# A change to a kernel

A Trainium2 kernel in Tile. Each change is traced through the code before it is run; then its result is given, and at the end why.

## The inputs

From the reference program:

~~~python
D_MODEL = 1024
BATCH = 1
SEQ = 1024
DEPTH = 1
DEC_BATCH = 8
DEC_SEQ = 1
PAST_LEN = 8192
PAGE_SIZE = 128
R_HEADS = 8
R_HEAD_DIM = 64
R_WIDTH = R_HEADS * R_HEAD_DIM
W_LORA = 64
A_LORA = 64
G_LORA = 128
R_GN_EPS = 64e-5
M_HEADS = 4
M_HEAD_DIM = 128
M_WIDTH = M_HEADS * M_HEAD_DIM
CONV_W = 4
MLSTM_CHUNK = 64
M_GN_EPS = 1e-5
D_FF = 4 * D_MODEL
RMS_EPS = 1e-6
R_SHIFT_COLS = 3 * R_WIDTH + W_LORA + A_LORA + G_LORA
M_COLS = 3 * M_WIDTH + 2 * M_HEADS
GATE_COLS = 2 * D_MODEL
IN_COLS = R_SHIFT_COLS + M_COLS + GATE_COLS
F32 = jnp.float32
kernel_name = 'rwkv7_mlstm_gated_hybrid_step'
_first_inputs = setup_inputs
_narrow_inputs = setup_inputs
~~~

The reference program's inputs, by name, type and shape:

~~~text
x_prompt: float32 [1, 1024, 1024]
x_sample: float32 [8, 1, 1024]
state_rwkv_shift: float32 [1, 8, 1024]
state_rwkv_wkv: float32 [1, 8, 8, 64, 64]
state_mlstm_C: float32 [1, 8, 4, 128, 128]
state_mlstm_n: float32 [1, 8, 4, 128]
state_mlstm_m: float32 [1, 8, 4]
state_mlstm_conv: float32 [1, 8, 3, 512]
norm_mix_g: float32 [1, 1024]
w_in: float32 [1, 1024, 5384]
r_mu: float32 [1, 1792]
r_w0: float32 [1, 512]
r_w2: float32 [1, 64, 512]
r_a0: float32 [1, 512]
r_a2: float32 [1, 64, 512]
r_g2: float32 [1, 128, 512]
r_kk: float32 [1, 512]
r_ka: float32 [1, 512]
r_rk: float32 [1, 8, 64]
r_gn_w: float32 [1, 512]
r_gn_b: float32 [1, 512]
r_up: float32 [1, 512, 1024]
m_conv_w: float32 [1, 4, 512]
m_conv_b: float32 [1, 512]
m_wq: float32 [1, 4, 128, 128]
m_wk: float32 [1, 4, 128, 128]
m_i_b: float32 [1, 4]
m_f_b: float32 [1, 4]
m_gn_w: float32 [1, 512]
m_skip: float32 [1, 512]
m_up: float32 [1, 512, 1024]
gate_b: float32 [1, 2048]
w_out: float32 [1, 1024, 1024]
norm_ffn_g: float32 [1, 1024]
ffn_w1: float32 [1, 1024, 4096]
ffn_w2: float32 [1, 4096, 1024]
norm_final_g: float32 [1024]
~~~

## The kernel

This version passes the check below. Parts that the changes do not touch are left out, as marked.

~~~python
import math
from contextlib import ExitStack
import concourse.bass as bass
import concourse.tile as tile
from concourse import mybir
from concourse._compat import with_exitstack
F32 = mybir.dt.float32
F32R = mybir.dt.float32r
AF = mybir.ActivationFunctionType
ALU = mybir.AluOpType
PSUM = bass.MemoryType.PSUM
DRAM = bass.MemoryType.DRAM
D = 1024
T = 1024
NS = 8
NT = T + NS
NX = NT + NS
KD = D // 128
FF = 4 * D
RH, RD = 8, 64
MH, MD = 4, 128
C = 64
NB = 4
BT = NB * C
GN = 344
GROUPS = [(0, 344), (344, 688), (688, 1032)]
RGROUPS = [(0, 344), (344, 688), (688, 1040)]
KAPPA = math.exp(-0.5)
RMS_EPS = 1e-6
R_GN_EPS = 64e-5
M_GN_EPS = 1e-5
PCOLS = {}
# ... lines 33 to 38 left out
NPAR = _off
CCOLS = {}
# ... lines 41 to 45 left out
NCON = _off
# ... lines 47 to 49 left out
    def put(name, a):
        c[: a.shape[0], CCOLS[name] : CCOLS[name] + a.shape[1]] = a
# ... lines 52 to 68 left out
def hybrid_step(ctx: ExitStack, tc: tile.TileContext, I: dict, O: dict):
    nc = tc.nc
    V, S, G, PE = nc.vector, nc.scalar, nc.gpsimd, nc.tensor
    dma = nc.sync.dma_start
    cp = ctx.enter_context(tc.tile_pool(name="cp", bufs=1))
    xp = ctx.enter_context(tc.tile_pool(name="xp", bufs=1))
    wp = ctx.enter_context(tc.tile_pool(name="wp", bufs=2))
    gp = ctx.enter_context(tc.tile_pool(name="gp", bufs=6))
    ps = ctx.enter_context(tc.tile_pool(name="ps", bufs=1, space=PSUM))
    dp = ctx.enter_context(tc.tile_pool(name="dp", bufs=1, space=DRAM))
    con = cp.tile([128, NCON], F32, name="con")
    par = cp.tile([128, NPAR], F32, name="par")
    bias = cp.tile([128, 8], F32, name="bias")
    par2 = cp.tile([128, 18], F32, name="par2")
    xo = cp.tile([128, KD, 9], F32, name="xo")
    d_gate = dp.tile([16, 128, NT], F32, name="d_gate")
    d_yr = dp.tile([4, 128, NT], F32, name="d_yr")
    d_sp = dp.tile([6, NS, 512], F32, name="d_sp")
    d_sy = dp.tile([NS, 512], F32, name="d_sy")
    def P(name, i=0, rows=slice(0, 128)):
        c0 = PCOLS[name] + i
        return par[rows, c0 : c0 + 1]
    def K(name, w, rows=slice(0, 128)):
        c0 = CCOLS[name]
        return con[rows, c0 : c0 + w]
    ident = K("id", 128)
    def mm(out, lhsT, rhs, start, stop):
        PE.matmul(out, lhsT, rhs, start=start, stop=stop)
    def tt(out, a, b, op):
        V.tensor_tensor(out, a, b, op)
    def stt(out, a, s, b, op0, op1):
        V.scalar_tensor_tensor(out, a, s, b, op0, op1)
    def act(out, in_, f, **kw):
        S.activation(out, in_, f, **kw)
    MUL, ADD, SUB, MAX, MIN = ALU.mult, ALU.add, ALU.subtract, ALU.max, ALU.min
    def bank(tag, name, bufs):
        return ps.tile([128, 512], F32, name=name, tag=tag, bufs=bufs)
    def bmain():
        return bank("mm", "psm", 2)
    def bb():
        return bank("b", "psb", 3)
    def bs():
        return bank("s", "pss", 2)
    def by():
        return bank("y", "psy", 1)
    def gst(name, dt=F32):
        return gp.tile([128, 360], dt, name=name, tag="gst")
    dma(par[:], I["par"])
    for i, v in enumerate([RMS_EPS, R_GN_EPS, M_GN_EPS, 1.0, 10.0 * math.log(2.0)]):
        G.memset(bias[:, i : i + 1], v)
    B_RMS, B_RGN, B_MGN, B_ONE, B_KK = (bias[:, i : i + 1] for i in range(5))
    def wload(src):
        raw = wp.tile([128, KD, 128], F32, name="wraw", tag="wraw")
        dma(raw[:], src)
        return raw
    def wsplit(raw):
        hi = wp.tile([128, KD, 128], F32R, name="whi", tag="whi")
        lo = wp.tile([128, KD, 128], F32R, name="wlo", tag="wlo")
        act(hi[:], raw[:], AF.Copy)
        tt(lo[:], raw[:], hi[:].bitcast(F32), SUB)
        return hi, lo
    def mm3(pt, n, w, ks, acts, c0, first=True, last=True):
        hi, lo = w
        for i, (k, a) in enumerate(zip(ks, acts)):
            xh, xl = a
            f, l = first and i == 0, last and i == len(ks) - 1
            mm(pt[:, :n], hi[:, k, :], xh[:, c0 : c0 + n], f, False)
            mm(pt[:, :n], hi[:, k, :], xl[:, c0 : c0 + n], False, False)
            mm(pt[:, :n], lo[:, k, :], xh[:, c0 : c0 + n], False, l)
    rctx = ExitStack()
    rp = rctx.enter_context(tc.tile_pool(name="rp", bufs=1))
    def R(shape, name, tag=None, bufs=1, dt=F32):
        return rp.tile(shape, dt, name=name, tag=tag or name, bufs=bufs)
    xtags = ["v", "v", "xm", "gt", "so", "vf", "sgf", "rw1"]
    xr = []
    for k in range(KD):
        b = 2 if xtags[k] == "v" else 1
        xr.append(R([128, NX], f"xr{k}", tag=xtags[k], bufs=b))
    for g, (c0, c1) in enumerate(RGROUPS):
        for k in range(KD):
            dma(xr[k][:, c0:c1], I["xT"][:, k, c0:c1])
        if g == 0:
            dma(con[:], I["con"])
    xa = []
    for k in range(KD):
        xh = xp.tile([128, NX], F32R, name=f"xh{k}", tag=f"x{2 * k}")
        xl = xp.tile([128, NX], F32R, name=f"xl{k}", tag=f"x{2 * k + 1}")
        xa.append((xh, xl))
    def rms_rstd(src, n, alloc):
        pt = bb()
        for k in range(KD):
            sq = alloc("sq")
            act(sq[:, :n], src(k), AF.Square)
            mm(pt[:, :n], K("ones", 128), sq[:, :n], k == 0, k == KD - 1)
        rs = alloc("rs")
        act(rs[:, :n], pt[:, :n], AF.Ln, scale=1.0 / D, bias=B_RMS)
        act(rs[:, :n], rs[:, :n], AF.Exp, scale=-0.5)
        return rs
    for g, (c0, c1) in enumerate(GROUPS):
        n = c1 - c0
        rs = rms_rstd(lambda k: xr[k][:, c0:c1], n, gst)
# ... lines 170 to 185 left out
        def f(g, pt):
            c0, c1 = RGROUPS[g]
            n = min(c1, NT) - c0
            m1 = carry.pop(g, None)
            if m1 is None:
                m1 = gst("m1")
                G.memset(m1[:, 0:1], 0.0)
            npr = min(c1, T) - c0
            act(m1[:, 1:npr + 1], pt[:, 0:npr], AF.Copy, scale=mu)
            if g < 2:
                nx = gst("m1")
                G.tensor_copy(nx[:, 0:1], m1[:, npr:npr + 1])
                carry[g + 1] = nx
            else:
                act(m1[:, npr : npr + NS], pt[:, NT - c0 : NX - c0], AF.Copy, scale=mu)
            stt(dst[:, c0 : c0 + n], pt[:, :n], omu, m1[:, 0:n], MUL, ADD)
        return f
    def evac_copy(dst, off=0):
        def f(g, pt):
            c0, c1 = GROUPS[g]
            act(dst[:, off + c0 : off + c1], pt[:, : c1 - c0], AF.Copy)
        return f
    def evac_gate(ti):
        def f(g, pt):
            c0, c1 = GROUPS[g]
            t = gst("gt")
            act(t[:, : c1 - c0], pt[:, : c1 - c0], AF.Identity, bias=P("gateb", ti))
            dma(d_gate[ti, :, c0:c1], t[:, : c1 - c0])
        return f
    def emit_jobs(js):
        n = len(js)
        raws, ws = {}, {}
        def load(i):
            if i < n and i not in raws:
                raws[i] = js[i]["load"]() if "load" in js[i] else wload(js[i]["src"])
        def split(i):
            if i < n and i not in ws:
                load(i)
                ws[i] = js[i]["split"](raws[i]) if "split" in js[i] else wsplit(raws[i])
# ... lines 225 to 227 left out
        for i, j in enumerate(js):
            load(i + 2)
            split(i + 1)
            w = ws.pop(i)
            raws.pop(i)
            j["run"](w)
            for f in j.get("after", ()):
                f()
    def proj(src, groups, evac, after=(), **kw):
        def run(w):
            for g, (c0, c1) in enumerate(groups):
                pt = bmain()
                mm3(pt, c1 - c0, w, range(KD), xa, c0)
                evac(g, pt)
        return dict(src=src, run=run, after=list(after), **kw)
    lw = R([128, NT], "lw")
    sxg = R([128, NT], "sxg")
    spk = R([128, 6, 4, NS], "spk")
    syb = R([128, 4, NS], "syb")
    sgg = R([128, 4, NS], "sgg")
    S_st = {}
    def lora_post():
        act(lw[0:64, :], lw[0:64, :], AF.Tanh)
        act(sxg[:], sxg[:], AF.Sigmoid)
    rt, kt_, vt_ = {}, {}, {}
    uv = {}
    lwt = {}
    sga = {}
    def rwkv_alloc(hp):
        rt[hp] = R([128, NT], "r", bufs=1)
        kt_[hp] = R([128, NT], "k", bufs=1)
        vt_[hp] = R([128, NT], "v", bufs=2)
    def rwkv_pre(hp):
        lwa = R([128, 128], "lwa", bufs=2)
        lwg = R([128, 128], "lwg", bufs=2)
        dma(lwa[:], I["lora"][hp])
        dma(lwg[:], I["rg2"][hp])
        lwt[hp] = lwg
        sg = R([128, NT], "sgf")
        a = R([128, NT], "af")
        for c0, c1 in GROUPS:
            for h, dst, nm in ((0, sg, "w0"), (1, a, "a0")):
                hr = slice(64 * h, 64 * h + 64)
                pw = bb()
                mm(pw[:, : c1 - c0], lwa[hr, :], lw[hr, c0:c1], True, True)
                act(dst[:, c0:c1], pw[:, : c1 - c0], AF.Identity, bias=P(nm, hp))
        act(sg[:], sg[:], AF.Sigmoid)
        act(a[:], a[:], AF.Sigmoid)
        sga[hp] = (sg, a)
    def rwkv_block(hp, q):
        r, k, v = rt[hp], kt_[hp], vt_[hp]
        t0 = q * BT
        n = BT + (NS if q == 3 else 0)
        cs = slice(t0, t0 + n)
        W = BT + NS
        if q == 0:
            st = R([128, 64], "S", bufs=2)
            G.memset(st[:], 0.0)
            S_st[hp] = st
            u0 = R([128, NB, 2, 64], "uv", bufs=2)
            uv[hp, 0] = u0
        lwg = lwt[hp]
        sg, a = sga[hp][0][:, cs], sga[hp][1][:, cs]
        sq = R([128, W], "sqq")
        act(sq[:, :n], k[:, cs], AF.Square, scale=P("kk", hp))
        pk = bb()
        mm(pk[:, :n], K("ones64", 128), sq[:, :n], True, True)
        rn = R([128, W], "rnq")
# ... lines 296 to 298 left out
        kk = rn
        stt(kk[:, :n], k[:, cs], P("kk", hp), rn[:, :n], MUL, MUL)
        k2 = R([128, W], "k2q")
        V.tensor_scalar(k2[:, :n], a, P("ka", hp), par2[:, 14 + hp : 15 + hp], MUL, ADD)
        tt(k2[:, :n], k2[:, :n], k[:, cs], MUL)
        nk = R([128, W], "nkq")
        stt(nk[:, :n], kk[:, :n], -1.0, a, MUL, MUL)
        rk = R([128, W], "sqq")
        stt(rk[:, :n], r[:, cs], P("rk", hp), k2[:, :n], MUL, MUL)
        pk2 = bb()
        mm(pk2[:, :n], K("ones64", 128), rk[:, :n], True, True)
        yb = R([128, W], "ybq", bufs=2)
        tt(yb[:, :n], v[:, cs], pk2[:, :n], MUL)
        if q == 3:
            e = slice(BT, BT + NS)
            act(spk[:, 0, hp, :], sg[:, e], AF.Exp, scale=-KAPPA)
            for i, src in enumerate([kk[:, e], nk[:, e], k2[:, e], r[:, T:NT], v[:, T:NT]]):
                G.tensor_copy(spk[:, i + 1, hp, :], src)
            G.tensor_copy(syb[:, hp, :], yb[:, e])
        c = R([128, BT], "cq")
        V.tensor_tensor_scan(c[:], K("rst", BT), sg[:, :BT], 0.0, MUL, ADD)
        c3 = c[:].rearrange("p (j t) -> p j t", j=NB)
        e1 = R([128, NB, 65], "e1q")
# ... lines 322 to 324 left out
        e2 = c3
        ecl = R([128, NB], "ecl", bufs=2)
        G.tensor_copy(ecl[:], e1[:, :, 64])
        def v3(x):
            return x.rearrange("p (j t) -> p j t", j=NB)
        ar = R([128, NB, 2, 64], "ar", bufs=2)
        tt(ar[:, :, 0, :], v3(kk[:, :BT]), e1[:, :, 0:64], MUL)
        tt(ar[:, :, 1, :], v3(r[:, t0 : t0 + BT]), e1[:, :, 1:65], MUL)
        bk = R([128, NB, 2, 64], "bk")
        for h, (sb, sk) in ((0, (1, 0)), (1, (0, 1))):
            hr = slice(64 * h, 64 * h + 64)
            tt(bk[hr, :, sb, :], v3(nk[hr, :BT]), e2[hr], MUL)
            tt(bk[hr, :, sk, :], v3(k2[hr, :BT]), e2[hr], MUL)
        gt = R([128, NB, 2, 128], "gt")
        for h in (0, 1):
            hr = slice(64 * h, 64 * h + 64)
            pg = bb()
            pg3 = pg[:].rearrange("p (j c) -> p j c", j=NB)
            for j in range(NB):
                mm(pg3[:, j, :], bk[hr, j, :, :], ar[hr, j, :, :], True, True)
            tt(gt[:, :, h, :], pg3, K("mG", 128).unsqueeze(1).to_broadcast([128, NB, 128]), MUL)
        bkd = R([128, NB, 2, 64], "bkd")
        tt(bkd[:].rearrange("p j s t -> p j (s t)"), bk[:].rearrange("p j s t -> p j (s t)"),
           e1[:, :, 64:65].to_broadcast([128, NB, 128]), MUL)
        bkt = R([128, NB, 128], "bkt", bufs=2)
        pt = bb()
        for j in range(NB):
            PE.transpose(pt[:, 128 * j : 128 * j + 128], bkd[:, j].rearrange("p s t -> p (s t)"), ident)
        act(bkt[:].rearrange("p j c -> p (j c)"), pt[:], AF.Copy)
        u = uv[hp, q]
        if q < 3:
            un = R([128, NB, 2, 64], "uv", bufs=2)
            uv[hp, q + 1] = un
        pv = bb()
        for j in range(NB):
            if t0 + 64 * j + 128 <= T:
                PE.transpose(pv[:, 128 * j : 128 * j + 128], v[:, t0 + 64 * j : t0 + 64 * j + 128], ident)
            else:
                PE.transpose(pv[0:64, 128 * j : 128 * j + 128], v[:, t0 + 64 * j : t0 + 64 * j + 64], ident)
        pv3 = pv[:].rearrange("p (j c) -> p j c", j=NB)
        act(u[0:64, :, 0, :], pv3[0:64, :, 0:64], AF.Copy)
# ... lines 366 to 368 left out
        if q == 0:
            pz = bb()
            mm(pz[64:128, 0:64], v[64:128, 0:64], K("i64", 64, slice(64, 128)), True, True)
            act(u[64:128, 0, 1, :], pz[64:128, 0:64], AF.Copy)
        tm = R([128, NB, 64], "tm")
        zt = R([128, NB, 64], "zt")
        yt = R([128, NB, 64], "yt")
        z6 = R([128, NB, 64], "z6", bufs=2)
        def bc(name):
            return K(name, 64).unsqueeze(1).to_broadcast([128, NB, 64])
        for h in (0, 1):
            hr = slice(64 - 64 * h, 128 - 64 * h)
            tt(zt[hr], gt[hr, :, h, 0:64], K("m1", 64, hr).unsqueeze(1).to_broadcast([64, NB, 64]), MUL)
        tt(zt[:], zt[:], bc("i64"), ADD)
        V.transpose(tm[:], zt[:])
        for m in (2, 4, 8, 16, 32):
            py = bb()
            py3 = py[:, 0:BT].rearrange("p (j c) -> p j c", j=NB)
            for j in range(NB):
                for h in (0, 1):
                    hr = slice(64 - 64 * h, 128 - 64 * h)
                    mm(py3[hr, j, :], gt[hr, j, h, 0:64], tm[hr, j, :], True, True)
            tt(yt[:], py3, bc(f"l{m}"), MUL)
            pq = bb()
            pq3 = pq[:, 0:BT].rearrange("p (j c) -> p j c", j=NB)
            for j in range(NB):
                for h in (0, 1):
                    hr = slice(64 - 64 * h, 128 - 64 * h)
                    if m < 32:
                        mm(pq3[hr, j, :], zt[hr, j, :], yt[hr, j, :], True, True)
                    else:
                        mm(pq3[hr, j, :], yt[hr, j, :], zt[hr, j, :], True, True)
            if m < 32:
                tt(tm[:], tm[:], pq3, ADD)
                V.transpose(zt[:], tm[:])
            else:
                tt(z6[:], zt[:], pq3, ADD)
        pyy = by()
        yy = pyy[:, 0:BT].rearrange("p (j c) -> p j c", j=NB)
        s0 = S_st[hp]
        for j in range(NB):
            p3 = bs()
            for h in (0, 1):
                hr, ho = slice(64 * h, 64 * h + 64), slice(64 - 64 * h, 128 - 64 * h)
                mm(p3[ho, 0:64], ar[hr, j, 0, :], s0[hr, :], True, False)
            for h in (0, 1):
                hr, ho = slice(64 * h, 64 * h + 64), slice(64 - 64 * h, 128 - 64 * h)
                mm(p3[ho, 0:64], gt[hr, j, h, 0:64], u[hr, j, h, :], False, True)
            xs = R([128, 64], "xs", bufs=2)
            V.tensor_copy(xs[:], p3[:, 0:64])
            for h in (0, 1):
                ho = slice(64 - 64 * h, 128 - 64 * h)
                mm(p3[ho, 64:128], z6[ho, j, :], xs[ho, :], True, True)
            V.tensor_copy(u[64:128, j, 0, :], p3[64:128, 64:128])
            act(u[0:64, j, 1, :], p3[0:64, 64:128], AF.Copy)
            for h in (0, 1):
                hr = slice(64 * h, 64 * h + 64)
                mm(p3[hr, 128:192], bkt[:, j, hr], u[:, j, h, :], True, True)
            s1 = R([128, 64], "S", bufs=2)
            stt(s1[:], s0[:], ecl[:, j : j + 1], p3[:, 128:192], MUL, ADD)
            for h in (0, 1):
                hr = slice(64 * h, 64 * h + 64)
                mm(yy[hr, j, :], s0[hr, :], ar[hr, j, 1, :], True, False)
            for h in (0, 1):
                hr = slice(64 * h, 64 * h + 64)
                mm(yy[hr, j, :], u[:, j, h, :], gt[:, j, h, 64:128], False, True)
            s0 = s1
        S_st[hp] = s0
        y = R([128, BT], "yq")
        act(y[:], pyy[:, 0:BT], AF.Copy)
        pm = bb()
        mm(pm[:, 0:BT], K("ones64", 128), y[:], True, True)
        stt(y[:], pm[:, 0:BT], -1.0 / RD, y[:], MUL, ADD)
        y2 = R([128, BT], "y2q")
        act(y2[:], y[:], AF.Square)
        pvv = bb()
        mm(pvv[:, 0:BT], K("ones64", 128), y2[:], True, True)
        act(y2[:], pvv[:, 0:BT], AF.Ln, scale=1.0 / RD, bias=B_RGN)
        act(y2[:], y2[:], AF.Exp, scale=-0.5)
        tt(y[:], y[:], y2[:], MUL)
        V.tensor_scalar(y[:], y[:], P("gnw", hp), P("gnb", hp), MUL, ADD)
        tt(y[:], y[:], yb[:, 0:BT], ADD)
        pgg = bb()
        mm(pgg[:, :n], lwg[:], sxg[:, cs], True, True)
        tt(v[:, t0 : t0 + BT], y[:], pgg[:, 0:BT], MUL)
        if q == 3:
            act(sgg[:, hp, :], pgg[:, BT : BT + NS], AF.Copy)
            dma(d_yr[hp, :, 0:T], v[:, 0:T])
            dma(O["pwkv"][hp], s0[:])
    def rwkv_samples():
        for i in range(6):
            tr = R([NS, 512], "str", tag="smp")
            pt = bb()
            for hp in range(4):
                PE.transpose(pt[0:NS, 128 * hp : 128 * hp + 128], spk[:, i, hp, :], ident)
            V.tensor_copy(tr[:], pt[0:NS, 0:512])
            dma(d_sp[i], tr[:])
        sv = R([128, 5, 64], "sv")
        vv = R([128, 32], "vv")
        yv = R([128, 32], "yv")
        sk = R([128, 8], "sk")
        kview = d_sp[0:5].rearrange("i b (h k) -> (b h) i k", h=RH)
        vview = d_sp[5].rearrange("b (h w v) -> (b h) w v", h=RH, w=2)
        for w in (0, 1):
            pr = slice(64 * w, 64 * w + 64)
            dma(sv[pr], kview)
            dma(vv[pr], vview[:, w, :])
        def bk_(i):
            return sv[:, i, :].unsqueeze(1).to_broadcast([128, 8, 64])
        for p in range(4):
            s8 = R([128, 8, 64], "s8", tag="bk")
            t8 = R([128, 8, 64], "t8", tag="bkd")
            for w in (0, 1):
                dma(s8[64 * w : 64 * w + 64], I["s_wkv"][:, 32 * w + 8 * p : 32 * w + 8 * p + 8, :])
# ... lines 483 to 490 left out
                dma(O["swkv"][:, 32 * w + 8 * p : 32 * w + 8 * p + 8, :], s8[64 * w : 64 * w + 64])
            tt(t8[:], s8[:], bk_(4), MUL)
            V.tensor_reduce(yv[:, 8 * p : 8 * p + 8], t8[:], mybir.AxisListType.X, ADD)
        yview = d_sy[:].rearrange("b (h w v) -> (b h) w v", h=RH, w=2)
        for w in (0, 1):
            dma(yview[:, w, :], yv[64 * w : 64 * w + 64, :])
        yt_ = R([NS, 512], "yts", tag="smp")
        dma(yt_[:], d_sy[:])
        pt = bb()
        for hp in range(4):
            PE.transpose(pt[:, NS * hp : NS * hp + NS], yt_[:, 128 * hp : 128 * hp + 128], ident[0:NS, 0:NS])
        y = R([128, 4, NS], "ys")
        y2 = R([128, 4, NS], "ys2")
        n = 4 * NS
        def f2(x):
            return x.rearrange("p h b -> p (h b)")
        V.tensor_copy(f2(y[:]), pt[:, 0:n])
        pm = bb()
        mm(pm[:, 0:n], K("ones64", 128), f2(y[:]), True, True)
        stt(f2(y[:]), pm[:, 0:n], -1.0 / RD, f2(y[:]), MUL, ADD)
        tt(y2[:], y[:], y[:], MUL)
        pv = bb()
        mm(pv[:, 0:n], K("ones64", 128), f2(y2[:]), True, True)
        act(f2(y2[:]), pv[:, 0:n], AF.Ln, scale=1.0 / RD, bias=B_RGN)
# ... lines 515 to 521 left out
        for hp in range(4):
            dma(d_yr[hp, :, T:NT], y[:, hp, :])
    NH = 512
# ... lines 525 to 532 left out
    MA, MB = slice(0, 4), slice(32, 36)
    MC, MD_ = slice(64, 68), slice(96, 100)
    def mgate_load():
        raw = R([128, KD, 8], "wraw8")
        dma(raw[:], I["wg"])
        return raw
    def mgate_split(raw):
        hi = wp.tile([128, KD, 128], F32R, name="whi", tag="whi")
        lo = wp.tile([128, KD, 128], F32R, name="wlo", tag="wlo")
        G.memset(hi[:].bitcast(F32), 0.0)
        G.memset(lo[:].bitcast(F32), 0.0)
        for i in (0, 1):
            act(hi[:, :, 32 * i : 32 * i + 4], raw[:, :, 4 * i : 4 * i + 4], AF.Copy)
            tt(lo[:, :, 32 * i : 32 * i + 4], raw[:, :, 4 * i : 4 * i + 4], hi[:, :, 32 * i : 32 * i + 4].bitcast(F32), SUB)
        return hi, lo
    def mgate_evac(g, pt):
        c0, c1 = GROUPS[g]
        if g == 0:
            mst["rw1"] = R([128, NT], "rw1")
            mst["rows"] = R([128, T], "rows")
        act(mst["rw1"][MA, c0:c1], pt[MA, : c1 - c0], AF.Identity, bias=P("ib", 0, MA))
        act(mst["rw1"][MB, c0:c1], pt[MB, : c1 - c0], AF.Identity, bias=P("fb", 0, MB))
    def mrows():
        rw, ro = mst["rw1"], mst["rows"]
        li, lf, b, m = rw[MA], rw[MB], rw[MC], rw[MD_]
        tmp = R([128, NT], "mtmp", tag="af")
        ta = tmp[MB]
        act(ta, lf, AF.Abs)
        act(ta, ta, AF.Exp, scale=-1.0)
        act(ta, ta, AF.Ln, bias=B_ONE[MB])
        stt(lf, lf, 0.0, ta, MIN, SUB)
        G.memset(ro[:], 0.0)
        V.tensor_tensor_scan(m[:, 0:T], lf[:, 0:T], li[:, 0:T], 0.0, ADD, MAX)
        for j in range(8):
            cs = slice(128 * j, 128 * j + 128)
            V.tensor_tensor_scan(b[:, cs], K("ones", 128, MB), lf[:, cs], 0.0, MUL, ADD)
        tt(ro[MA], li[:, 0:T], b[:, 0:T], SUB)
        tt(ro[MD_], b[:, 0:T], m[:, 0:T], SUB)
        V.tensor_scalar_mul(ro[MC], m[:, 0:T], -1.0)
        mp = R([128, 8], "mp")
        G.memset(mp[:], 0.0)
        V.tensor_copy(mp[MD_, 1:8], m[:, 127 : T - 128 : 128])
        tt(ro[MB].rearrange("p (j t) -> p j t", j=8), ro[MD_].rearrange("p (j t) -> p j t", j=8),
           mp[MD_].unsqueeze(2).to_broadcast([4, 8, 128]), ADD)
        dma(O["pm"], m[:, T - 1 : T])
        for hf in (0, 1):
            pt = bb()
            for j in range(4):
                PE.transpose(pt[:, 128 * j : 128 * j + 128], ro[:, 512 * hf + 128 * j : 512 * hf + 128 * j + 128], ident)
            p3 = pt[:].rearrange("p (j c) -> p j c", j=4)
            js = slice(4 * hf, 4 * hf + 4)
            V.tensor_copy(gu[:, js, :], p3[:, :, 0:4])
            act(gw[:, js, :], p3[:, :, 32:36], AF.Exp)
            act(ge[:, js, :], p3[:, :, 64:68], AF.Exp)
        pt = bb()
        for h in range(4):
            mm(pt[:, 8 * h : 8 * h + 8], ident[:, 32 + h : 33 + h].to_broadcast([128, 128]), ro[:, 127::128], True, True)
        act(gg[:].rearrange("p h j -> p (h j)"), pt[:, 0:32], AF.Exp)
        sm = R([128, 4, NS], "sm")
        G.memset(sm[:], 0.0)
        m0 = R([128, NS], "m0")
        dma(m0[MB, :], I["m0"])
        lis, lfs = li[:, T:NT], lf[:, T:NT]
        g0, mn = sm[MB, 3, :], sm[MD_, 3, :]
        tt(g0, lfs, m0[MB, :], ADD)
        tt(mn, g0, lis, MAX)
        dma(O["sm"], mn)
        sx = R([128, NS], "sx")
        G.memset(sx[:], 0.0)
        tt(sx[MA, :], lis, mn, SUB)
        tt(sx[MB, :], g0, mn, SUB)
        V.tensor_scalar_mul(sx[MC, :], mn, -1.0)
        act(sx[:], sx[:], AF.Exp)
        pt = bb()
        for i in range(3):
            for h in range(4):
                c = 32 * i + h
                mm(pt[:, 32 * i + 8 * h : 32 * i + 8 * h + 8], ident[:, c : c + 1].to_broadcast([128, 128]), sx[:], True, True)
        V.tensor_copy(smb[:].rearrange("p i h b -> p (i h b)"), pt[:, 0:96])
    def mlstm_alloc(h):
        xm = R([128, 3 + NT], "xm")
        so = R([128, NT], "so")
        vf = R([128, NT], "vf")
        xs = R([128, 4, NS], "xcs", bufs=2)
        wqk = R([128, 2, 128], "wqk", bufs=2)
        G.memset(xm[:, 0:3], 0.0)
        dma(xs[:, 0:3, :], I["conv0"][h])
        dma(wqk[:], I["wqk"][h])
        mst[h] = dict(xm=xm, so=so, vf=vf, xs=xs, wqk=wqk)
    def mlstm_head(h):
        d = mst[h]
        xm, so, vf, xs, wqk = d["xm"], d["so"], d["vf"], d["xs"], d["wqk"]
        rw, ro = mst["rw1"], mst["rows"]
        xc = R([128, NT], "xc", tag="gt")
        cw = [P("cw", 4 * j + h) for j in range(4)]
        G.tensor_copy(xs[:, 3, :], xm[:, 3 + T : 3 + NT])
        V.tensor_scalar(xc[:, 0:T], xm[:, 0:T], cw[0], P("cb", h), MUL, ADD)
        V.tensor_scalar(xc[:, T:NT], xs[:, 0, :], cw[0], P("cb", h), MUL, ADD)
        for j in (1, 2, 3):
            stt(xc[:, 0:T], xm[:, j : j + T], cw[j], xc[:, 0:T], MUL, ADD)
            stt(xc[:, T:NT], xs[:, j, :], cw[j], xc[:, T:NT], MUL, ADD)
        dma(O["pconv"][h], xm[:, T : T + 3])
        dma(O["sconv"][h], xs[:, 1:4, :])
        sl = R([128, NT], "sl", tag="sgf")
        act(sl[:], xc[:], AF.Sigmoid)
        act(so[:], so[:], AF.Sigmoid)
        tt(xc[:], xc[:], sl[:], MUL)
        sx = R([128, NT], "skx", tag="sgf")
        act(sx[:], xc[:], AF.Copy, scale=P("mskip", h))
        ym = R([128, NT], f"ym{h}", tag=["r", "k", "lw", "sxg"][h])
        ymt[h] = ym
        cn = R([128, 129], "cn", bufs=2)
        G.memset(cn[:], 0.0)
        qs = MD ** -0.5
        for hf in (0, 1):
            c0 = NH * hf
            cs = slice(c0, c0 + NH)
            q = R([128, NH], "mq", tag="ar", bufs=2)
            k = R([128, NH], "mk", tag="ar", bufs=2)
            for i, dst, sc in ((0, q, qs), (1, k, 1.0)):
                pt = bb()
                mm(pt[:], wqk[:, i, :], xc[:, cs], True, True)
                act(dst[:], pt[:], AF.Copy, scale=sc)
            win = R([128, 4, 128], "win", tag="uv", bufs=2)
            pe_ = bb()
            mm(pe_[:], ident[:, 96 + h : 97 + h].to_broadcast([128, 128]), ro[:, cs], True, True)
            for j in range(4):
                stt(win[:, j, :], pe_[:, 128 * j : 128 * j + 128], gu[:, 4 * hf + j, h : h + 1], K("cm", 128), ADD, ADD)
# ... lines 661 to 665 left out
            tt(kt[:], pt[:].rearrange("p (j c) -> p j c", j=4), win[:, :, 127:128].to_broadcast([128, 4, 128]), MUL)
            vt = R([128, 4, 129], "mvt", tag="bkt", bufs=2)
            pt = bb()
            for j in range(4):
                PE.transpose(pt[:, 128 * j : 128 * j + 128], vf[:, c0 + 128 * j : c0 + 128 * j + 128], ident)
            act(vt[:, :, 0:128], pt[:].rearrange("p (j c) -> p j c", j=4), AF.Copy)
            G.memset(vt[:, :, 128:129], 1.0)
            pt = bb()
            for j in range(4):
                js = slice(128 * j, 128 * j + 128)
                mm(pt[:, js], k[:, js], q[:, js], True, True)
            tt(win[:].rearrange("p j c -> p (j c)"), pt[:], win[:].rearrange("p j c -> p (j c)"), MUL)
            num = R([128, 4, 129], "num", tag="uv", bufs=2)
            for j in range(4):
                jj = 4 * hf + j
                pb = bs()
                mm(pb[:, 0:129], q[:, 128 * j : 128 * j + 128], cn[:], True, True)
                ib = R([128, 129], "ib", bufs=2)
                act(ib[:], pb[:, 0:129], AF.Copy, scale=gw[:, jj, h : h + 1])
                pa = bs()
                mm(pa[:, 0:129], win[:, j, :], vt[:, j, :], True, True)
                tt(num[:, j, :], pa[:, 0:129], ib[:], ADD)
                pc = by()
                mm(pc[:, 0:129], kt[:, j, :], vt[:, j, :], True, True)
                c1 = R([128, 129], "cn", bufs=2)
                stt(c1[:], cn[:], gg[:, h, jj : jj + 1], pc[:, 0:129], MUL, ADD)
# ... lines 692 to 711 left out
            for j in range(4):
                PE.transpose(pt[:, 128 * j : 128 * j + 128], num[:, j, 0:128], ident)
            stt(ym[:, cs], pt[:], P("mgnw", h), sx[:, cs], MUL, ADD)
            tt(ym[:, cs], ym[:, cs], so[:, cs], MUL)
        dma(O["pC"][h], cn[:, 0:128])
        dma(O["pn"][h], cn[:, 128:129])
        wi, ws, em = (smb[:, i, h, :] for i in range(3))
        C0 = R([128, NS, 128], "smp", tag="smp")
        n0 = R([128, NS], "n0")
        dma(C0[:], I["C0"][h])
        dma(n0[:], I["n0"][h])
        pt = bs()
        mm(pt[:, 0:8], wqk[:, 0, :], xc[:, T:NT], True, True)
        mm(pt[:, 8:16], wqk[:, 1, :], xc[:, T:NT], True, True)
        qq = R([128, NS], "qq")
        kk = R([128, NS], "kq")
        act(qq[:], pt[:, 0:8], AF.Copy, scale=qs)
        tt(kk[:], pt[:, 8:16], wi, MUL)
        pt = bs()
        PE.transpose(pt[0:NS, 0:128], kk[:], ident)
        PE.transpose(pt[0:NS, 128:256], vf[:, T:NT], ident)
        kv = R([NS, 256], "kvt", tag="cq")
        V.tensor_copy(kv[:], pt[0:NS, 0:256])
        vb = R([NS, NS, 128], "vb", tag="af")
        tt(vb[:], kv[:, 128:256].unsqueeze(1).to_broadcast([NS, NS, 128]),
           ident[0:NS, 0:NS].unsqueeze(2).to_broadcast([NS, NS, 128]), MUL)
        tt(C0[:], C0[:], ws.unsqueeze(2).to_broadcast([128, NS, 128]), MUL)
        for i in (0, 1):
            pt = bb()
            mm(pt[:], kv[:, 0:128], vb[:, 4 * i : 4 * i + 4, :].rearrange("p b e -> p (b e)"), True, True)
            tt(C0[:, 4 * i : 4 * i + 4, :].rearrange("p b e -> p (b e)"), C0[:, 4 * i : 4 * i + 4, :].rearrange("p b e -> p (b e)"), pt[:], ADD)
        tt(n0[:], n0[:], ws, MUL)
# ... lines 744 to 747 left out
        tt(nq[:], n0[:], qq[:], MUL)
        pt = bs()
        for b in range(NS):
            mm(pt[:, b : b + 1], C0[:, b, :], qq[:, b : b + 1], True, True)
# ... lines 752 to 768 left out
        tt(ym[:, T:NT], hh[:], so[:, T:NT], MUL)
    def gate(i):
        return proj(I["win"][26 + i], GROUPS, evac_gate(i))
    def rj(ti, get, after=()):
        def ev(g, pt):
            evs[ti](g, pt)
        evs = {}
        def run(w):
            evs[ti] = evac_shift(get(), ti)
            for g, (c0, c1) in enumerate(RGROUPS):
                pt = bmain()
                mm3(pt, c1 - c0, w, range(KD), xa, c0)
                evs[ti](g, pt)
        return dict(src=I["win"][ti], run=run, after=list(after))
    def mj(ti, get, off=0, after=()):
        def run(w):
            f = evac_copy(get(), off)
            for g, (c0, c1) in enumerate(GROUPS):
                pt = bmain()
                mm3(pt, c1 - c0, w, range(KD), xa, c0)
                f(g, pt)
        return dict(src=I["win"][ti], run=run, after=list(after))
    js = [rj(12, lambda: lw), rj(13, lambda: sxg, after=[lora_post])]
    gi = 0
    blocks = []
    for hp in range(4):
        js.append(rj(hp, lambda hp=hp: (rwkv_alloc(hp), rt[hp])[1], after=[lambda hp=hp: rwkv_pre(hp)]))
        js.append(rj(4 + hp, lambda hp=hp: kt_[hp]))
        js.append(rj(8 + hp, lambda hp=hp: vt_[hp]))
        for q in range(4):
            if gi < 14 and (hp < 3 or q < 2):
                js.append(gate(gi))
                gi += 1
            js[-1]["after"].append(lambda hp=hp, q=q: rwkv_block(hp, q))
    js.append(proj(None, GROUPS, mgate_evac, load=mgate_load, split=mgate_split, after=[mrows]))
    js[-1]["after"].append(rwkv_samples)
    for h in range(4):
        js.append(mj(14 + h, lambda h=h: (mlstm_alloc(h), mst[h]["xm"])[1], 3))
        js.append(mj(22 + h, lambda h=h: mst[h]["so"]))
        js.append(mj(18 + h, lambda h=h: mst[h]["vf"], after=[lambda h=h: mlstm_head(h)]))
    while gi < 16:
        js.append(gate(gi))
        gi += 1
    emit_jobs(js)
    ya = []
    for k in range(8):
        if k < 4:
            src = R([128, NT], "yr", tag="v", bufs=2)
            dma(src[:], d_yr[k])
        else:
            src = ymt[k - 4]
        yh = xp.tile([128, NX], F32R, name=f"yh{k}", tag=f"x{2 * k}")
        yl = xp.tile([128, NX], F32R, name=f"yl{k}", tag=f"x{2 * k + 1}")
        for c0, c1 in GROUPS:
            act(yh[:, c0:c1], src[:, c0:c1], AF.Copy)
            tt(yl[:, c0:c1], src[:, c0:c1], yh[:, c0:c1].bitcast(F32), SUB)
        ya.append((yh, yl))
    rctx.close()
    lp = ctx.enter_context(tc.tile_pool(name="lp", bufs=1))
    cnt = [0]
    def bl():
        cnt[0] += 1
        return bank("mm", "psm", 2) if cnt[0] % 5 < 2 else bank("b", "psb", 3)
    xres = [lp.tile([128, NT], F32, name=f"xres{k}") for k in range(KD)]
    for k in range(KD):
        dma(xres[k][:], I["xT"][:, k, 0:NT])
    ha = [(lp.tile([128, NT], F32R, name=f"hh{k}", tag=f"h{2 * k}"), lp.tile([128, NT], F32R, name=f"hl{k}", tag=f"h{2 * k + 1}"))
# ... lines 836 to 857 left out
    def add_sq(m, g):
        c0, c1 = GROUPS[g]
        n = c1 - c0
        if m == 0:
            accs[g] = lp.tile([128, GN], F32, name=f"acc{g}", tag=f"acc{g}")
            act(accs[g][:, :n], xres[m][:, c0:c1], AF.Square)
        else:
            sq = gst("sq2")
            act(sq[:, :n], xres[m][:, c0:c1], AF.Square)
            tt(accs[g][:, :n], accs[g][:, :n], sq[:, :n], ADD)
    def rstd_of(g):
        c0, c1 = GROUPS[g]
        n = c1 - c0
        pt = bs()
        mm(pt[:, :n], K("ones", 128), accs[g][:, :n], True, True)
        rs = accs[g]
        act(rs[:, :n], pt[:, :n], AF.Ln, scale=1.0 / D, bias=B_RMS)
        act(rs[:, :n], rs[:, :n], AF.Exp, scale=-0.5)
        return rs
    def res_run(m, acts, last):
        def run(w):
            for g, (c0, c1) in enumerate(GROUPS):
                n = c1 - c0
                pt = bl()
                mm3(pt, n, w, range(8), acts, c0)
                tt(xres[m][:, c0:c1], xres[m][:, c0:c1], pt[:, :n], ADD)
                if last:
                    add_sq(m, g)
        return run
    hn = []
    def norm2():
        for k in range(KD):
            hn.append((xp.tile([128, NX], F32R, name=f"nh{k}", tag=f"x{2 * k}"), xp.tile([128, NX], F32R, name=f"nl{k}", tag=f"x{2 * k + 1}")))
        for g, (c0, c1) in enumerate(GROUPS):
            n = c1 - c0
            rs = rstd_of(g)
            for k in range(KD):
                t = gst("xt2")
                stt(t[:, :n], xres[k][:, c0:c1], P("g2", k), rs[:, :n], MUL, MUL)
                act(hn[k][0][:, c0:c1], t[:, :n], AF.Copy)
                tt(hn[k][1][:, c0:c1], t[:, :n], hn[k][0][:, c0:c1].bitcast(F32), SUB)
    def ffn1_run(hid, m):
        def run(w):
            hid[m] = (lp.tile([128, NT], F32R, name=f"fh{m}", tag=f"h{2 * m}"), lp.tile([128, NT], F32R, name=f"fl{m}", tag=f"h{2 * m + 1}"))
            for g, (c0, c1) in enumerate(GROUPS):
                n = c1 - c0
                pt = bl()
                mm3(pt, n, w, range(8), hn, c0)
                r, s = gst("rl"), gst("s2")
                act(r[:, :n], pt[:, :n], AF.Relu)
                act(hid[m][0][:, c0:c1], r[:, :n], AF.Square)
                tt(s[:, :n], r[:, :n], r[:, :n], MUL)
                tt(hid[m][1][:, c0:c1], s[:, :n], hid[m][0][:, c0:c1].bitcast(F32), SUB)
        return run
    js = [dict(src=I["wup"][m], run=up_run(m)) for m in range(8)]
# ... lines 913 to 926 left out
_IN = ["xT", "par", "con", "win", "wg", "lora", "rg2", "wqk", "wup", "wout", "w1", "w2", "s_wkv", "C0", "n0", "m0", "conv0"]
_OUT = {"yT": (8, 128, NT), "xo": (128, 8, 9), "pwkv": (4, 128, 64), "swkv": (64, 64, 64), "pC": (4, 128, 128), "pn": (4, 128, 1),
# ... lines 929 to 936 left out
    def put(name, a):
        a = a.reshape(-1, 128).T
        par[:, PCOLS[name] : PCOLS[name] + a.shape[1]] = a
# ... lines 940 to 948 left out
    def tiles(a):
        k, c = a.shape
        return a.reshape(k // 128, 128, c // 128, 128).transpose(2, 1, 0, 3)
# ... lines 952 to 988 left out
def kernel(**inputs):
    import concourse.bacc as _bacc
    from concourse.bass_utils import run_bass_kernel_spmd as _run
    nc = _bacc.Bacc("TRN2", target_bir_lowering=False, num_devices=1)
    arrays = lay_out(inputs)
    I = {k: nc.dram_tensor(f"in_{k}", a.shape, F32, kind="ExternalInput").ap() for k, a in arrays.items()}
    O = {k: nc.dram_tensor(f"out_{k}", s, F32, kind="ExternalOutput").ap() for k, s in _OUT.items()}
    with tile.TileContext(nc) as tc:
        hybrid_step(tc, I, O)
    r = _run(nc, [{f"in_{k}": a for k, a in arrays.items()}], core_ids=[0]).results[0]
    return gather({k: r[f"out_{k}"] for k in _OUT})
~~~

## The check

Each version is built for the chip and then run in the instruction-level simulator with its race detector on. The run must end, and the outputs must be finite and agree with the reference within bounds. A version can fail by a data race, a semaphore race, a deadlock, NaN or inf, wrong values, a read of memory that it has not written, or a refusal by the build. The simulator fills memory that was never written with NaN and refuses most reads of bytes that still belong to an earlier tile. Tile gives a tile its slot at its first write; tiles of one tag take their slots in the order in which the code first writes them, while other ready work may be reordered; a deadlock over slots is found when the kernel is built.

## Change 1, to the kernel above

~~~diff
--- before.py
+++ after.py
@@ -99,7 +99,13 @@
     def stt(out, a, s, b, op0, op1):
         V.scalar_tensor_tensor(out, a, s, b, op0, op1)
     def act(out, in_, f, **kw):
-        S.activation(out, in_, f, **kw)
+        return S.activation(out, in_, f, **kw)
+    def log_exp_set(after=None):
+        if after is None:
+            S.preload_act_table_set("natural_log_exp_and_others")
+            return
+        with tc.issue_after(after.ins):
+            S.preload_act_table_set("natural_log_exp_and_others")
     MUL, ADD, SUB, MAX, MIN = ALU.mult, ALU.add, ALU.subtract, ALU.max, ALU.min
     def bank(tag, name, bufs):
         return ps.tile([128, 512], F32, name=name, tag=tag, bufs=bufs)
@@ -107,13 +113,16 @@
         return bank("mm", "psm", 2)
     def bb():
         return bank("b", "psb", 3)
+    def bt():
+        return bank("t", "pst", 1)
     def bs():
-        return bank("s", "pss", 2)
+        return bank("s", "pss", 1)
     def by():
         return bank("y", "psy", 1)
     def gst(name, dt=F32):
         return gp.tile([128, 360], dt, name=name, tag="gst")
     dma(par[:], I["par"])
+    log_exp_set()
     for i, v in enumerate([RMS_EPS, R_GN_EPS, M_GN_EPS, 1.0, 10.0 * math.log(2.0)]):
         G.memset(bias[:, i : i + 1], v)
     B_RMS, B_RGN, B_MGN, B_ONE, B_KK = (bias[:, i : i + 1] for i in range(5))
@@ -142,7 +151,7 @@
     xtags = ["v", "v", "xm", "gt", "so", "vf", "sgf", "rw1"]
     xr = []
     for k in range(KD):
-        b = 2 if xtags[k] == "v" else 1
+        b = 2 if xtags[k] in ("v", "gt") else 1
         xr.append(R([128, NX], f"xr{k}", tag=xtags[k], bufs=b))
     for g, (c0, c1) in enumerate(RGROUPS):
         for k in range(KD):
@@ -248,14 +257,15 @@
     S_st = {}
     def lora_post():
         act(lw[0:64, :], lw[0:64, :], AF.Tanh)
-        act(sxg[:], sxg[:], AF.Sigmoid)
+        log_exp_set(act(sxg[:], sxg[:], AF.Sigmoid))
     rt, kt_, vt_ = {}, {}, {}
     uv = {}
     lwt = {}
     sga = {}
+    ctxs = {}
     def rwkv_alloc(hp):
-        rt[hp] = R([128, NT], "r", bufs=1)
-        kt_[hp] = R([128, NT], "k", bufs=1)
+        rt[hp] = R([128, NT], "r", tag=["r", "xm"][hp % 2])
+        kt_[hp] = R([128, NT], "k", tag=["k", "so"][hp % 2])
         vt_[hp] = R([128, NT], "v", bufs=2)
     def rwkv_pre(hp):
         lwa = R([128, 128], "lwa", bufs=2)
@@ -264,17 +274,19 @@
         dma(lwg[:], I["rg2"][hp])
         lwt[hp] = lwg
         sg = R([128, NT], "sgf")
-        a = R([128, NT], "af")
+        a = R([128, NT], "af", tag="vf")
         for c0, c1 in GROUPS:
             for h, dst, nm in ((0, sg, "w0"), (1, a, "a0")):
                 hr = slice(64 * h, 64 * h + 64)
                 pw = bb()
                 mm(pw[:, : c1 - c0], lwa[hr, :], lw[hr, c0:c1], True, True)
                 act(dst[:, c0:c1], pw[:, : c1 - c0], AF.Identity, bias=P(nm, hp))
-        act(sg[:], sg[:], AF.Sigmoid)
-        act(a[:], a[:], AF.Sigmoid)
+        a1 = act(sg[:], sg[:], AF.Sigmoid)
+        with tc.issue_after(a1.ins):
+            a2 = act(a[:], a[:], AF.Sigmoid)
+        log_exp_set(a2)
         sga[hp] = (sg, a)
-    def rwkv_block(hp, q):
+    def rwkv_front(hp, q):
         r, k, v = rt[hp], kt_[hp], vt_[hp]
         t0 = q * BT
         n = BT + (NS if q == 3 else 0)
@@ -286,7 +298,6 @@
             S_st[hp] = st
             u0 = R([128, NB, 2, 64], "uv", bufs=2)
             uv[hp, 0] = u0
-        lwg = lwt[hp]
         sg, a = sga[hp][0][:, cs], sga[hp][1][:, cs]
         sq = R([128, W], "sqq")
         act(sq[:, :n], k[:, cs], AF.Square, scale=P("kk", hp))
@@ -335,7 +346,8 @@
             hr = slice(64 * h, 64 * h + 64)
             tt(bk[hr, :, sb, :], v3(nk[hr, :BT]), e2[hr], MUL)
             tt(bk[hr, :, sk, :], v3(k2[hr, :BT]), e2[hr], MUL)
-        gt = R([128, NB, 2, 128], "gt")
+        yield
+        gt = R([128, NB, 2, 128], "gt", bufs=2)
         for h in (0, 1):
             hr = slice(64 * h, 64 * h + 64)
             pg = bb()
@@ -382,14 +394,15 @@
         tt(zt[:], zt[:], bc("i64"), ADD)
         V.transpose(tm[:], zt[:])
         for m in (2, 4, 8, 16, 32):
-            py = bb()
+            yield
+            py = bt()
             py3 = py[:, 0:BT].rearrange("p (j c) -> p j c", j=NB)
             for j in range(NB):
                 for h in (0, 1):
                     hr = slice(64 - 64 * h, 128 - 64 * h)
                     mm(py3[hr, j, :], gt[hr, j, h, 0:64], tm[hr, j, :], True, True)
             tt(yt[:], py3, bc(f"l{m}"), MUL)
-            pq = bb()
+            pq = bt()
             pq3 = pq[:, 0:BT].rearrange("p (j c) -> p j c", j=NB)
             for j in range(NB):
                 for h in (0, 1):
@@ -403,10 +416,20 @@
                 V.transpose(zt[:], tm[:])
             else:
                 tt(z6[:], zt[:], pq3, ADD)
+        ctxs[hp, q] = (ar, gt, bkt, z6, ecl, yb)
+    def rwkv_back(hp, q):
+        v = vt_[hp]
+        t0 = q * BT
+        n = BT + (NS if q == 3 else 0)
+        cs = slice(t0, t0 + n)
+        lwg = lwt[hp]
+        u = uv[hp, q]
+        ar, gt, bkt, z6, ecl, yb = ctxs.pop((hp, q))
         pyy = by()
         yy = pyy[:, 0:BT].rearrange("p (j c) -> p j c", j=NB)
         s0 = S_st[hp]
         for j in range(NB):
+            yield
             p3 = bs()
             for h in (0, 1):
                 hr, ho = slice(64 * h, 64 * h + 64), slice(64 - 64 * h, 128 - 64 * h)
@@ -434,6 +457,7 @@
                 mm(yy[hr, j, :], u[:, j, h, :], gt[:, j, h, 64:128], False, True)
             s0 = s1
         S_st[hp] = s0
+        yield
         y = R([128, BT], "yq")
         act(y[:], pyy[:, 0:BT], AF.Copy)
         pm = bb()
@@ -555,7 +579,7 @@
     def mrows():
         rw, ro = mst["rw1"], mst["rows"]
         li, lf, b, m = rw[MA], rw[MB], rw[MC], rw[MD_]
-        tmp = R([128, NT], "mtmp", tag="af")
+        tmp = R([128, NT], "mtmp", tag="sgf")
         ta = tmp[MB]
         act(ta, lf, AF.Abs)
         act(ta, ta, AF.Exp, scale=-1.0)
@@ -623,7 +647,7 @@
         d = mst[h]
         xm, so, vf, xs, wqk = d["xm"], d["so"], d["vf"], d["xs"], d["wqk"]
         rw, ro = mst["rw1"], mst["rows"]
-        xc = R([128, NT], "xc", tag="gt")
+        xc = R([128, NT], "xc", tag="gt", bufs=2)
         cw = [P("cw", 4 * j + h) for j in range(4)]
         G.tensor_copy(xs[:, 3, :], xm[:, 3 + T : 3 + NT])
         V.tensor_scalar(xc[:, 0:T], xm[:, 0:T], cw[0], P("cb", h), MUL, ADD)
@@ -634,8 +658,10 @@
         dma(O["pconv"][h], xm[:, T : T + 3])
         dma(O["sconv"][h], xs[:, 1:4, :])
         sl = R([128, NT], "sl", tag="sgf")
-        act(sl[:], xc[:], AF.Sigmoid)
-        act(so[:], so[:], AF.Sigmoid)
+        a1 = act(sl[:], xc[:], AF.Sigmoid)
+        with tc.issue_after(a1.ins):
+            a2 = act(so[:], so[:], AF.Sigmoid)
+        log_exp_set(a2)
         tt(xc[:], xc[:], sl[:], MUL)
         sx = R([128, NT], "skx", tag="sgf")
         act(sx[:], xc[:], AF.Copy, scale=P("mskip", h))
@@ -682,7 +708,7 @@
                 mm(pb[:, 0:129], q[:, 128 * j : 128 * j + 128], cn[:], True, True)
                 ib = R([128, 129], "ib", bufs=2)
                 act(ib[:], pb[:, 0:129], AF.Copy, scale=gw[:, jj, h : h + 1])
-                pa = bs()
+                pa = bt()
                 mm(pa[:, 0:129], win[:, j, :], vt[:, j, :], True, True)
                 tt(num[:, j, :], pa[:, 0:129], ib[:], ADD)
                 pc = by()
@@ -732,7 +758,7 @@
         PE.transpose(pt[0:NS, 128:256], vf[:, T:NT], ident)
         kv = R([NS, 256], "kvt", tag="cq")
         V.tensor_copy(kv[:], pt[0:NS, 0:256])
-        vb = R([NS, NS, 128], "vb", tag="af")
+        vb = R([NS, NS, 128], "vb", tag="gt", bufs=2)
         tt(vb[:], kv[:, 128:256].unsqueeze(1).to_broadcast([NS, NS, 128]),
            ident[0:NS, 0:NS].unsqueeze(2).to_broadcast([NS, NS, 128]), MUL)
         tt(C0[:], C0[:], ws.unsqueeze(2).to_broadcast([128, NS, 128]), MUL)
@@ -788,18 +814,36 @@
                 mm3(pt, c1 - c0, w, range(KD), xa, c0)
                 f(g, pt)
         return dict(src=I["win"][ti], run=run, after=list(after))
-    js = [rj(12, lambda: lw), rj(13, lambda: sxg, after=[lora_post])]
+    def run_gens(*gens):
+        gens = list(gens)
+        while gens:
+            for g in list(gens):
+                if next(g, gens) is gens:
+                    gens.remove(g)
+    def rkv(hp):
+        return [rj(hp, lambda: (rwkv_alloc(hp), rt[hp])[1]), rj(4 + hp, lambda: kt_[hp]), rj(8 + hp, lambda: vt_[hp])]
+    js = [rj(12, lambda: lw), rj(13, lambda: sxg, after=[lora_post])] + rkv(0)
     gi = 0
-    blocks = []
-    for hp in range(4):
-        js.append(rj(hp, lambda hp=hp: (rwkv_alloc(hp), rt[hp])[1], after=[lambda hp=hp: rwkv_pre(hp)]))
-        js.append(rj(4 + hp, lambda hp=hp: kt_[hp]))
-        js.append(rj(8 + hp, lambda hp=hp: vt_[hp]))
-        for q in range(4):
-            if gi < 14 and (hp < 3 or q < 2):
-                js.append(gate(gi))
-                gi += 1
-            js[-1]["after"].append(lambda hp=hp, q=q: rwkv_block(hp, q))
+    blocks = [(hp, q) for hp in range(4) for q in range(4)]
+    def step(i):
+        def f():
+            if i < len(blocks) and blocks[i][1] == 0:
+                rwkv_pre(blocks[i][0])
+            gens = []
+            if i < len(blocks):
+                gens.append(rwkv_front(*blocks[i]))
+            if i > 0:
+                gens.append(rwkv_back(*blocks[i - 1]))
+            run_gens(*gens)
+        return f
+    for i, (hp, q) in enumerate(blocks):
+        if q < 3:
+            js.append(gate(gi))
+            gi += 1
+        js[-1]["after"].append(step(i))
+        if hp < 3 and q > 0:
+            js.append(rkv(hp + 1)[q - 1])
+    js[-1]["after"].append(step(16))
     js.append(proj(None, GROUPS, mgate_evac, load=mgate_load, split=mgate_split, after=[mrows]))
     js[-1]["after"].append(rwkv_samples)
     for h in range(4):
~~~

### Trace

1. The hunks, in order.
 - `act` returns its instruction. `log_exp_set` preloads an activation table set on ScalarE, optionally behind an instruction via `issue_after`.
 - New PSUM tag "t" with 1 buffer; "s" goes from 2 to 1. `log_exp_set()` is called near the start.
 - `xr` tiles of tag "gt" get bufs 2.
 - `lora_post` preloads after its Sigmoid.
 - `rwkv_alloc`: r alternates tags r/xm, k alternates k/so.
 - `rwkv_pre`: `a` moves from tag "af" to "vf"; its two Sigmoids are chained.
 - `rwkv_block` becomes generators `rwkv_front` and `rwkv_back`; gt gets bufs 2; py/pq move to tag "t"; `ctxs` carries six tiles.
 - `mrows`: tmp moves to "sgf". `mlstm_head`: xc gets "gt" with bufs 2, pa moves to `bt()`, vb moves to "gt".
 - Job list: gate jobs, `rkv(hp+1)` jobs spread over the steps, and `step(i)`, which runs front of block i together with back of block i-1.

2. PSUM count: mm 2 + b 3 + t 1 + s 1 + y 1 = 8 banks of 2 KiB, the whole of PSUM as the Trainium skill's PSUM page gives it. Before: 2+3+2+1 = 8. The total fits.

3. SBUF: tag "gt" gains one slot of its largest tile, `xr` with NX = 1040 fp32 = 4160 B. Tag "af" loses all its printed users (`a`, mtmp, vb), 1032 × 4 = 4128 B. Net growth is 32 B among the printed lines. "vf", "xm" and "so" already held `[128, NX]` tiles through `xtags`.

4. Tag "t" with one bank. For m = 2: py is written by eight matmuls and read by `tt(yt[:], py3, ...)`; then pq needs the bank. The matmuls of pq read yt, which comes after that read. Then pq is read by the `tt` into tm, and the next py reads the new tm. Each tile is dead before its successor must be written. In `mlstm_head`, pa is read by `tt(num...)` before the next j. This closes on the data dependence itself.

5. Tag "s" with one bank. In `rwkv_back` p3 of trip j is last read by the `stt` into s1; p3 of trip j+1 first multiplies by that s1. In `mlstm_head` pb is read into ib, which needs nothing of tag "s". No cycle in these places. Printed `pt = bs()` pairs later in the head: the first pt is read into qq and kk before the second is transposed from kk. Some users lie in left-out lines 752-768 and are not judged.

6. Order of the generators. `run_gens(*gens)` calls `next` on the front first, then on the back, in rounds. Generators yield None, so `next(g, gens) is gens` holds only at exhaustion. In step 0 only the front runs; in step 16 only the back. In steps 1..15, round 1 traces the front down to the `yield` before gt, then the back down to the `yield` in its j = 0 trip; round 2 traces gt and the transposes of the front, then the whole of trip j = 0 of the back.

7. Tiles carried across the skew: ar, bkt, z6, ecl and yb already had bufs 2; gt now has 2. In step i the front writes the new one while the back still reads the old one, and the one from block i-2 was finished in step i-1. Two suffice. v has 2 slots: (hp) and (hp+1), the latter first written in the job after step 4hp+3, when the back of hp-1 is finished. r and k alternate tags, so r of hp+1 does not wait on r of hp.

8. uv, bufs 2: is a third tile live? In step 1, front(0,1) has u = uv[0,1] and un = uv[0,2], while back(0,0) uses uv[0,0]. Whether un is written in front(0,1) rests on lines 366-368, which are left out. If it is, un's slot waits for the last matmul of back(0,0), which reads only ctxs tiles, u and S and needs nothing after un; later-traced ready work may go first. No cycle is shown.

9. S, bufs 2, is unchanged: `st = R([128, 64], "S", bufs=2)` in the front when q == 0, and `s1 = R([128, 64], "S", bufs=2)` in each trip of the back. Steps 0 to 3: the front of (0,0) writes st; back(0,0) in step 1, j = 0, writes s1 into the second slot while reading st; st is then released. The chain alternates two slots through back(0,2) in step 3. Its last tile, call it X, is `S_st[0]`.

10. Step 4: blocks[4] = (1,0), with back of (0,3). Round 1, front: q == 0, so `G.memset(st[:], 0.0)` is the next first write of tag S. X holds one slot; st of hp = 1, call it Y, takes the other once X's predecessor is released. Round 2, back(0,3), j = 0: `stt(s1[:], s0[:], ecl[:, j : j + 1], p3[:, 128:192], MUL, ADD)` with s0 = X first-writes a third tile, Z.

11. Can Z get a slot? X is read by the very `stt` that writes Z, and by the later matmul `mm(yy[hr, j, :], s0[hr, :], ...)`, so X is not released before Z is written. Y is read only in back(1,0), reached in step 5: matmuls with `s0[hr, :]` and the `stt` of its j = 0 trip. That `stt` writes another S tile, which comes after Z in the tag's write order. So Y is not released before Z either.

12. Could reordering rescue it by letting Z go before Y? First writes of one tag keep code order: the memset of Y is traced in round 1, before any trip of the back. Y therefore goes first and both slots are held. In the code before the change the last S tile of (0,3) had been written before st of (1,0), so two were live at most; the skew adds the third.

13. Remaining places. The table-set preloads only affect which set is active; a function missing from a set would matter, but the Trainium skill says a compiler pass puts a load before each activation that needs one. Gate count: 12 in the loop, then `while gi < 16` emits the rest. vb and mtmp reuse tags whose earlier readers are traced earlier.

14. Weighing: the S tag needs three slots at step 4 and has two. The cycle (Z waits for X or Y; X's release needs Z; Y's release needs an S tile after Z) holds on every schedule, and slots are settled at build, before any value is computed. No printed line shows an earlier refusal; the unprinted API behaviour of the preload is the residual risk. The forecast is a deadlock over slots found when the kernel is built.

Verdict before the run: it deadlocks (chance of passing: 4 in 100).

### Result

The version deadlocked.

~~~text
DeadlockException: Deadlock detected!
Tile lwg_4211 (needed by I-4213, InstDMACopy from kernel.py::274) is waiting for a slot of tag 'lwg' (without tag= or offset=, a tile's tag is its name) of pool 'rp' (bufs=2); all of that tag's slots are held by lwg_2523, lwg_932.
Tile n0_8701 (needed by I-8703, InstDMACopy from kernel.py::748) is waiting for a slot of tag 'n0' (without tag= or offset=, a tile's tag is its name) of pool 'rp' (bufs=1); all of that tag's slots are held by n0_8131.
Tile xcs_8767 (needed by I-8770, InstDMACopy from kernel.py::643) is waiting for a slot of tag 'xcs' (without tag= or offset=, a tile's tag is its name) of pool 'rp' (bufs=2); all of that tag's slots are held by xcs_7627, xcs_8197.
Tile wqk_8768 (needed by I-8771, InstDMACopy from kernel.py::644) is waiting for a slot of tag 'wqk' (without tag= or offset=, a tile's tag is its name) of pool 'rp' (bufs=2); all of that tag's slots are held by wqk_7628, wqk_8198.
Tile S_2644 (needed by I-2645, InstTensorScalarPtr from kernel.py::100) is waiting for a slot of tag 'S' (without tag= or offset=, a tile's tag is its name) of pool 'rp' (bufs=2); all of that tag's slots are held by S_2274, S_2549.
Tile e1q_3403 (needed by I-3404, InstMemset from kernel.py::333) is waiting for a slot of tag 'e1q' (without tag= or offset=, a tile's tag is its name) of pool 'rp' (bufs=1); all of that tag's slots are held by e1q_2943.
Tile uv_2611 (needed by I-2619, InstActivation from kernel.py::102) is waiting for a slot of tag 'uv' (without tag= or offset=, a tile's tag is its name) of pool 'rp' (bufs=2); all of that tag's slots are held by uv_1752, uv_2551.
Tile sqq_2935 (needed by I-2936, InstTensorScalarPtr from kernel.py::100) is waiting for a slot of tag 'sqq' (without tag= or offset=, a tile's tag is its name) of pool 'rp' (bufs=1); all of that tag's slots are held by sqq_2921.
[cut]
~~~

## Trying a fix

Steps 9 to 12 found it: S_2644 is Z, waiting with bufs=2 behind S_2274 and S_2549, which are X and Y. A repair must supply either a third slot or a later first write of `st`; delaying it to `rwkv_back` takes no SBUF.

~~~diff
--- before.py
+++ after.py
@@ -294,7 +294,4 @@
         W = BT + NS
         if q == 0:
-            st = R([128, 64], "S", bufs=2)
-            G.memset(st[:], 0.0)
-            S_st[hp] = st
             u0 = R([128, NB, 2, 64], "uv", bufs=2)
             uv[hp, 0] = u0
@@ -426,4 +423,8 @@
         u = uv[hp, q]
         ar, gt, bkt, z6, ecl, yb = ctxs.pop((hp, q))
+        if q == 0:
+            st = R([128, 64], "S", bufs=2)
+            G.memset(st[:], 0.0)
+            S_st[hp] = st
         pyy = by()
         yy = pyy[:, 0:BT].rearrange("p (j c) -> p j c", j=NB)
~~~

`st` of (1,0) is now first written in step 5, after the last S tile of (0,3), so two S tiles are live at most. No front reads S. The uv line probably cascades: back(0,3) needs no new uv tile and can free its own. The single s and t banks in left-out lines, and the SBUF total, remain the risks; a pass is likelier than not. Chance of passing: 80 in 100.

The patched version passed the check.

The run confirms the cause: with `st` first written in `rwkv_back`, two S slots suffice and no deadlock remains (the patched version was not run on a chip). The patch cures the fault and keeps the skew; it gives up only the early memset of `st`. "must supply either" is too strong: a tag of its own for each head's states would also remove this wait, at the price of more SBUF. The forecast's "t banks in left-out lines" is false: every `bt()` call is printed.

## Why change 1 failed

The deciding rule stands under the check: a tile takes its slot at its first write, in code order within a tag. Before the change, `rwkv_block(0, 3)` came wholly before `st` of the next head in code order, so its last `s1` was written first and the old chain's tiles were free to be released.

On a chip. The build stops while the instructions are being ordered, so no program exists and nothing reaches a chip.

The trace in hindsight. Steps 10 to 12 decided it.

Step 8 rested on left-out lines 366-368. The message does list uv_2611 as waiting, yet the patched version leaves "uv" at two slots and passes, so that wait was no cycle of its own. Step 5 left lines 752-768 open; the pass shows no deadlock there. The preload that step 14 kept as a residual risk also passed the check.

To carry over. When a loop body is split so that the front of the next block is traced before the back of the previous one, list the live tiles of each carried state tag at the seam where a new chain is initialised. Count the initial tile as well as the old chain's source and destination.
